# Differential attention: pair-wise hand-off of the inverse-RMS rows through DRAM, and placement of the saved-output reload in the last head

A Trainium2 kernel in raw Bass, reviewed for correctness before it was run.

## The reference

~~~python
import math
import jax, jax.numpy as jnp
from jax import lax
import numpy as np
D_MODEL = 1024
BATCH = 1
SEQ = 128
DEPTH = 2
DEC_BATCH = 1
DEC_SEQ = 1024
PAST_LEN = 128
GRID_W = 64
N_MIXERS = 2
N_DIFF_LAYERS = (DEPTH + 1) // 2
N_GQA_LAYERS = DEPTH // 2
DIFF_HEADS = 8
DIFF_HEAD_DIM = 64
DIFF_WIDTH = DIFF_HEADS * 2 * DIFF_HEAD_DIM
GQA_HEADS = 16
GQA_KV_HEADS = 4
GQA_GROUP = GQA_HEADS // GQA_KV_HEADS
GQA_HEAD_DIM = 64
GQA_Q_WIDTH = GQA_HEADS * GQA_HEAD_DIM
GQA_KV_WIDTH = GQA_KV_HEADS * GQA_HEAD_DIM
ROPE_DIM = 64
ROPE_THETA = 10000.0
D_FF = 2816
CONV_WIDTH = 3
Q_BLOCK = 128
NORM_EPS = 1e-6
N_MOD = 6
kernel_name = "hybrid_diffattn_gqa_convffn_dit_step"
def rms_norm(x, w):
    xf = x.astype(jnp.float32)
    y = xf * lax.rsqrt(jnp.mean(xf * xf, axis=-1, keepdims=True) + NORM_EPS)
    return (y * w.astype(jnp.float32)).astype(x.dtype)
def axial_rope_tables(n_tokens, dtype):
    n_rows = n_tokens // GRID_W
    row, col = jnp.meshgrid(jnp.arange(n_rows, dtype=jnp.float32),
                            jnp.arange(GRID_W, dtype=jnp.float32), indexing="ij")
    row, col = row.reshape(-1), col.reshape(-1)
    axis_dim = ROPE_DIM // 2
    inv_freq = ROPE_THETA ** (-jnp.arange(0, axis_dim, 2, dtype=jnp.float32) / axis_dim)
    ang_r = row[:, None] * inv_freq
    ang_c = col[:, None] * inv_freq
    ang = jnp.concatenate([ang_r, ang_r, ang_c, ang_c], axis=-1)
    return jnp.cos(ang).astype(dtype), jnp.sin(ang).astype(dtype)
def rotate_half_axial(x):
    a = ROPE_DIM // 2
    h = a // 2
    xr, xc = x[..., :a], x[..., a:]
    rh = lambda u: jnp.concatenate([-u[..., h:], u[..., :h]], axis=-1)
    return jnp.concatenate([rh(xr), rh(xc)], axis=-1)
def apply_rope(x, cos, sin):
    return x * cos + rotate_half_axial(x) * sin
def sweep_query_blocks(block_fn, q):
    *lead, s, d = q.shape
    nb = s // Q_BLOCK
    qb = jnp.moveaxis(q.reshape(*lead, nb, Q_BLOCK, d), -3, 0)
    out = lax.map(block_fn, qb)
    out = jnp.moveaxis(out, 0, -3)
    return out.reshape(*out.shape[:-3], s, out.shape[-1])
def diff_qkv(h, w_qkv, rope):
    b, s, _ = h.shape
    q, k, v = jnp.split(h @ w_qkv, 3, axis=-1)
    heads = lambda t: t.reshape(b, s, DIFF_HEADS, 2 * DIFF_HEAD_DIM).transpose(0, 2, 1, 3)
    q, k, v = heads(q), heads(k), heads(v)
    if rope is not None:
        cos, sin = rope
        def rot(t):
            t5 = t.reshape(b, DIFF_HEADS, s, 2, DIFF_HEAD_DIM)
            return apply_rope(t5, cos[:, None], sin[:, None]).reshape(t.shape)
        q, k = rot(q), rot(k)
    return q, k, v
def diff_attend(q, k, v, lam_params, lam_init, subln_w):
    lp = lam_params.astype(jnp.float32)
    lam = jnp.exp(jnp.sum(lp[0] * lp[1])) - jnp.exp(jnp.sum(lp[2] * lp[3])) + lam_init
    k1, k2 = k[..., :DIFF_HEAD_DIM], k[..., DIFF_HEAD_DIM:]
    scale = DIFF_HEAD_DIM ** -0.5
    def block(qb):
        q1, q2 = qb[..., :DIFF_HEAD_DIM], qb[..., DIFF_HEAD_DIM:]
        p1 = jax.nn.softmax(jnp.einsum("bhqd,bhkd->bhqk", q1, k1).astype(jnp.float32) * scale, axis=-1)
        p2 = jax.nn.softmax(jnp.einsum("bhqd,bhkd->bhqk", q2, k2).astype(jnp.float32) * scale, axis=-1)
        a = (p1 - lam * p2).astype(v.dtype)
        return jnp.einsum("bhqk,bhkd->bhqd", a, v)
    o = sweep_query_blocks(block, q)
    o = rms_norm(o, subln_w) * (1.0 - lam_init)
    b, nh, s, dv = o.shape
    return o.transpose(0, 2, 1, 3).reshape(b, s, nh * dv)
def gqa_qkv(h, w_qkv, q_norm_w, k_norm_w, rope):
    b, s, _ = h.shape
    qkv = h @ w_qkv
    q = qkv[..., :GQA_Q_WIDTH].reshape(b, s, GQA_KV_HEADS, GQA_GROUP, GQA_HEAD_DIM).transpose(0, 2, 3, 1, 4)
    k = qkv[..., GQA_Q_WIDTH:GQA_Q_WIDTH + GQA_KV_WIDTH].reshape(b, s, GQA_KV_HEADS, GQA_HEAD_DIM).transpose(0, 2, 1, 3)
    v = qkv[..., GQA_Q_WIDTH + GQA_KV_WIDTH:].reshape(b, s, GQA_KV_HEADS, GQA_HEAD_DIM).transpose(0, 2, 1, 3)
    q, k = rms_norm(q, q_norm_w), rms_norm(k, k_norm_w)
    if rope is not None:
        cos, sin = rope
        q, k = apply_rope(q, cos, sin), apply_rope(k, cos, sin)
    return q, k, v
def gqa_attend(q, k, v):
    scale = GQA_HEAD_DIM ** -0.5
    def block(qb):
        p = jax.nn.softmax(jnp.einsum("bhgqd,bhkd->bhgqk", qb, k).astype(jnp.float32) * scale, axis=-1)
        return jnp.einsum("bhgqk,bhkd->bhgqd", p.astype(v.dtype), v)
    o = sweep_query_blocks(block, q)
    b, hk, g, s, d = o.shape
    return o.transpose(0, 3, 1, 2, 4).reshape(b, s, hk * g * d)
def conv_ffn(h, w_up, conv_w, conv_b, w_down):
    u = h @ w_up
    s = u.shape[1]
    up = jnp.pad(u, ((0, 0), (1, 1), (0, 0)))
    u = up[:, :s] * conv_w[0] + up[:, 1:s + 1] * conv_w[1] + up[:, 2:s + 2] * conv_w[2] + conv_b
    g, val = jnp.split(u, 2, axis=-1)
    return (jax.nn.silu(g) * val) @ w_down
def adaln_params(cond, mod_w, mod_b):
    m = jax.nn.silu(cond) @ mod_w + mod_b
    return jnp.split(m[:, None, :], N_MOD, axis=-1)
def modulate(x, norm_w, shift, scale):
    return rms_norm(x, norm_w) * (1.0 + scale) + shift
def lambda_init(layer_idx):
    return 0.8 - 0.6 * math.exp(-0.3 * layer_idx)
def setup_inputs(seed: int = 0) -> dict:
    key = jax.random.key(seed)
    ks = jax.random.split(key, 25)
    nrm = lambda k, shape: jax.random.normal(k, shape, jnp.float32)
    dh2 = 2 * DIFF_HEAD_DIM
    return {
        "x_prompt": nrm(ks[0], (BATCH, SEQ, D_MODEL)),
        "x_sample": nrm(ks[1], (DEC_BATCH, DEC_SEQ, D_MODEL)),
        "cache_k_diff": nrm(ks[2], (DEC_BATCH, N_DIFF_LAYERS, DIFF_HEADS, PAST_LEN, dh2)),
        "cache_v_diff": nrm(ks[3], (DEC_BATCH, N_DIFF_LAYERS, DIFF_HEADS, PAST_LEN, dh2)),
        "cache_k_gqa": nrm(ks[4], (DEC_BATCH, N_GQA_LAYERS, GQA_KV_HEADS, PAST_LEN, GQA_HEAD_DIM)),
        "cache_v_gqa": nrm(ks[5], (DEC_BATCH, N_GQA_LAYERS, GQA_KV_HEADS, PAST_LEN, GQA_HEAD_DIM)),
        "c": nrm(ks[6], (DEC_BATCH, D_MODEL)),
        "c_ctx": nrm(ks[7], (D_MODEL,)),
        "mod_w": nrm(ks[8], (DEPTH, D_MODEL, N_MOD * D_MODEL)) * D_MODEL ** -0.5,
        "mod_b": nrm(ks[9], (DEPTH, N_MOD * D_MODEL)) * 0.02,
        "norm_attn": 1.0 + 0.05 * nrm(ks[10], (DEPTH, D_MODEL)),
        "norm_ffn": 1.0 + 0.05 * nrm(ks[11], (DEPTH, D_MODEL)),
        "w_qkv_diff": nrm(ks[12], (N_DIFF_LAYERS, D_MODEL, 3 * DIFF_WIDTH)) * D_MODEL ** -0.5,
        "w_o_diff": nrm(ks[13], (N_DIFF_LAYERS, DIFF_WIDTH, D_MODEL)) * DIFF_WIDTH ** -0.5,
        "lambda_diff": 0.1 * nrm(ks[14], (N_DIFF_LAYERS, 4, DIFF_HEAD_DIM)),
        "subln_diff": 1.0 + 0.05 * nrm(ks[15], (N_DIFF_LAYERS, dh2)),
        "w_qkv_gqa": nrm(ks[16], (N_GQA_LAYERS, D_MODEL, GQA_Q_WIDTH + 2 * GQA_KV_WIDTH)) * D_MODEL ** -0.5,
        "w_o_gqa": nrm(ks[17], (N_GQA_LAYERS, GQA_Q_WIDTH, D_MODEL)) * GQA_Q_WIDTH ** -0.5,
        "q_norm_gqa": 1.0 + 0.05 * nrm(ks[18], (N_GQA_LAYERS, GQA_HEAD_DIM)),
        "k_norm_gqa": 1.0 + 0.05 * nrm(ks[19], (N_GQA_LAYERS, GQA_HEAD_DIM)),
        "w_up": nrm(ks[20], (DEPTH, D_MODEL, 2 * D_FF)) * D_MODEL ** -0.5,
        "conv_w": nrm(ks[21], (DEPTH, CONV_WIDTH, 2 * D_FF)) * CONV_WIDTH ** -0.5,
        "conv_b": nrm(ks[22], (DEPTH, 2 * D_FF)) * 0.02,
        "w_down": nrm(ks[23], (DEPTH, D_FF, D_MODEL)) * D_FF ** -0.5,
        "final_norm": 1.0 + 0.05 * nrm(ks[24], (D_MODEL,)),
    }
def reference(x_prompt, x_sample, cache_k_diff, cache_v_diff, cache_k_gqa, cache_v_gqa, c, c_ctx,
              mod_w, mod_b, norm_attn, norm_ffn, w_qkv_diff, w_o_diff, lambda_diff, subln_diff,
              w_qkv_gqa, w_o_gqa, q_norm_gqa, k_norm_gqa, w_up, conv_w, conv_b, w_down, final_norm):
    def token_mixer(h, l, rope, ctx_kv):
        j = l // N_MIXERS
        if l % N_MIXERS == 0:
            q, k, v = diff_qkv(h, w_qkv_diff[j], rope)
            kk, vv = (k, v) if ctx_kv is None else (jnp.concatenate([ctx_kv[0], k], axis=2),
                                                     jnp.concatenate([ctx_kv[1], v], axis=2))
            o = diff_attend(q, kk, vv, lambda_diff[j], lambda_init(l), subln_diff[j])
            return o @ w_o_diff[j], k, v
        q, k, v = gqa_qkv(h, w_qkv_gqa[j], q_norm_gqa[j], k_norm_gqa[j], rope)
        kk, vv = (k, v) if ctx_kv is None else (jnp.concatenate([ctx_kv[0], k], axis=2),
                                                 jnp.concatenate([ctx_kv[1], v], axis=2))
        o = gqa_attend(q, kk, vv)
        return o @ w_o_gqa[j], k, v
    def layer(x, cond, l, rope, ctx_kv):
        sh_a, sc_a, g_a, sh_f, sc_f, g_f = adaln_params(cond, mod_w[l], mod_b[l])
        o, k, v = token_mixer(modulate(x, norm_attn[l], sh_a, sc_a), l, rope, ctx_kv)
        x = x + g_a * o
        f = conv_ffn(modulate(x, norm_ffn[l], sh_f, sc_f), w_up[l], conv_w[l], conv_b[l], w_down[l])
        return x + g_f * f, k, v
    xp = x_prompt
    kd, vd, kg, vg = [], [], [], []
    for l in range(DEPTH):
        xp, k, v = layer(xp, c_ctx[None, :], l, None, None)
        if l % N_MIXERS == 0:
            kd.append(k); vd.append(v)
        else:
            kg.append(k); vg.append(v)
    y_prompt = rms_norm(xp, final_norm)
    new_k_diff = jnp.stack(kd, axis=1)
    new_v_diff = jnp.stack(vd, axis=1)
    new_k_gqa = jnp.stack(kg, axis=1)
    new_v_gqa = jnp.stack(vg, axis=1)
    xs = x_sample
    rope = axial_rope_tables(xs.shape[1], xs.dtype)
    for l in range(DEPTH):
        j = l // N_MIXERS
        if l % N_MIXERS == 0:
            ctx_kv = (cache_k_diff[:, j], cache_v_diff[:, j])
        else:
            ctx_kv = (cache_k_gqa[:, j], cache_v_gqa[:, j])
        xs, _, _ = layer(xs, c, l, rope, ctx_kv)
    y_sample = rms_norm(xs, final_norm)
    return (y_prompt, y_sample, new_k_diff, new_v_diff, new_k_gqa, new_v_gqa)
_drawn_inputs = setup_inputs
def setup_inputs(seed=0):
    import zlib
    import numpy as np
    out = dict(_drawn_inputs(seed))
    spreads = {}
    factors = {'cache_k_gqa': 5.487, 'cache_v_gqa': 5.064, 'q_norm_gqa': 8.0, 'conv_b': 3.801}
    for name, (base, spread) in spreads.items():
        noise = np.random.default_rng([zlib.crc32(name.encode()), seed]).standard_normal(out[name].shape)
        drawn = base * np.exp(spread * noise) if base else spread * noise
        out[name] = __import__('jax').numpy.asarray(drawn.astype(out[name].dtype))
    for name, factor in factors.items():
        out[name] = (out[name] * factor).astype(out[name].dtype)
    return out
~~~

## The kernel before

This version read memory that it had not written, or went out of bounds:

~~~text
RuntimeError: Attempt to read data for sbuf tensor da_r (id: 64) accessed memory that's partially uninitialized
~~~

Parts that the change does not touch are left out, as marked.

~~~python
from collections import namedtuple
from contextlib import ExitStack
import numpy as np
import concourse.bass as bass
from concourse import mybir
F32 = mybir.dt.float32
F32R = mybir.dt.float32r
ALU = mybir.AluOpType
ACT = mybir.ActivationFunctionType
AX = mybir.AxisListType
P = 128
D = 1024
KC = D // P
NS = 1024
NP = 128
T = NS + NP
TT = T // P
NB = 384
NN = T // NB
PAST = 128
EPS = 1e-6
GRID_W = 64
HEADS = 8
DH = 64
SCALE = DH ** -0.5
KW = PAST + NS + NP
QT = NS // P
NKEY = PAST + NS
D_FF = 2816
FC = D_FF // P
GROUPS = FC // 2
PADT = NS + 1 + NP
WORK = 6
LAMBDA_INIT = 0.2
SH_A, SC_A, G_A, SH_F, SC_F, G_F = (KC * i for i in range(6))
NMOD = 6 * KC
# ... lines 37 to 45 left out
class Ring:
    def __init__(self, before, per_head, names, head):
        self.names = {n: i for i, n in enumerate(names)}
        assert len(self.names) == len(names)
        self.before, self.per_head, self.head = before, per_head, head
        self.index = 0 if head is None else head
# ... lines 52 to 83 left out
def build(nc, a):
# ... lines 85 to 87 left out
    with ctx:
        sb = lambda n, s, d=F32: ctx.enter_context(nc.sbuf_tensor(n, s, d))
        g.PS = ctx.enter_context(nc.psum_tensor("psum", [P, 8, 512], F32))
# ... lines 91 to 102 left out
        g.r_rows = nc.dram_tensor("r_rows", [2, 2, P], F32, kind="Internal").ap()
        g.x_save = nc.dram_tensor("x_save", [P, KC, T], F32, kind="Internal").ap()
# ... lines 105 to 108 left out
        g.oh_save = nc.dram_tensor("oh_save", [HEADS, P, T], F32, kind="Internal").ap()
        g.ol_save = nc.dram_tensor("ol_save", [HEADS, P, T], F32, kind="Internal").ap()
        with ExitStack() as s:
            g.x = s.enter_context(nc.sbuf_tensor("x_a", [P, KC, T], F32))
            phase_input(g)
        for layer in range(2):
            with ExitStack() as s:
                (phase_diff_attention, phase_gqa_attention)[layer](g)
            with ExitStack() as s:
                g.x = s.enter_context(nc.sbuf_tensor(f"x_{layer}", [P, KC, T], F32))
# ... lines 119 to 121 left out
PC_C, PC_CTX, PC_NA, PC_NF, PC_FIN, PC_SUB, PC_QN, PC_KN = 0, 8, 16, 32, 48, 56, 57, 58
PC_MB = P
PC_CW = 2 * P
PC_CB = PC_CW + 2 * 3 * 2 * FC
def scope(g, name, sbufs, sems, shared=None, reused=False):
    s = ExitStack()
    held = {n: s.enter_context(g.nc.sbuf_tensor(f"{name}_{n}", shape, dt)) for n, (shape, dt) in sbufs.items()}
    for n in sems.split():
        if reused:
            held[n] = g.nc.alloc_semaphore(name=f"{name}_{n}")
        elif shared is None:
            held[n] = s.enter_context(g.nc.semaphore(f"{name}_{n}"))
        else:
            if n not in shared:
                shared[n] = g.stack.enter_context(g.nc.semaphore(n))
# ... lines 137 to 150 left out
OUT_DMAS = (1, 4)
# ... lines 152 to 169 left out
OUT_LOADS = 16 * 2 * (HEADS - 1)
def load_outputs(g, sp, b):
    for k in range(HEADS - 1):
        sp.dma_start(g.Hh[:, k, :].bitcast(F32), g.oh_save[k]).then_inc(b.o_in, 16)
        sp.dma_start(g.Hl[:, k, :].bitcast(F32), g.ol_save[k]).then_inc(b.o_in, 16)
def store_output(g, pool, b, h, p, last, y, start):
    t0, n = PAIRS[p]
    pieces = 2 * (len(PAIRS) * h + p)
    cols = slice(t0 * P, (t0 + n) * P)
    y = y[:, 0:n * P]
    if last:
        hi, lo = g.Hh[:, HEADS - 1, cols], g.Hl[:, HEADS - 1, cols]
    else:
        hi, lo = b.yh[:, 0:n * P], b.yl[:, 0:n * P]
        pool.wait_ge(b.y_out, 16 * pieces + 16)
    pool.tensor_tensor(hi, y, g.one[:, :].to_broadcast([P, n * P]), ALU.mult).then_inc(b.y_split, 1)
    pool.wait_ge(b.y_split, pieces + start + 1)
    pool.tensor_tensor(lo, y, hi.bitcast(F32), ALU.subtract).then_inc(b.y_split, 1)
    if not last:
        pool.wait_ge(b.y_split, pieces + start + 2)
        for save, part in ((g.oh_save, hi), (g.ol_save, lo)):
            pool.dma_start(save[bass.ds(h, 1), :, cols].rearrange("o p t -> (o p) t"), part.bitcast(F32)).then_inc(b.y_out, 16)
def add_gated(g, dve, m, n, bank, gate):
    for lo, hi, cond in ((n * NB, min((n + 1) * NB, NS), 0), (max(n * NB, NS), (n + 1) * NB, 1)):
# ... lines 194 to 197 left out
WO_ORDER = [(m, n) for m in range(KC - 2) for n in range(NN)] + [(m, n) for n in range(NN) for m in (KC - 2, KC - 1)]
DN_ORDER = [(m, n) for n in range(NN) for m in range(KC)]
WO_END = {m: max(i for i, (mm, _) in enumerate(WO_ORDER) if mm == m) + 1 for m in range(KC)}
# ... lines 201 to 286 left out
HEAD_UNITS = [HEADS, 0]
AHEAD_BANKS = ((0, 2), (1, 3))
# ... lines 289 to 304 left out
def phase_input(g):
# ... lines 306 to 318 left out
    with stack, nc.Block() as block:
        @block.sync
        def _(sp):
            sp.wait_ge(b.zeroed, 1)
            R = b.rows
# ... lines 324 to 489 left out
def phase_trunk(g, layer):
# ... lines 491 to 500 left out
    DN = KC * NN
# ... lines 502 to 504 left out
    NEXT_UNITS = [("K", 0), ("Q", 0)]
# ... lines 506 to 850 left out
def phase_final(g):
    nc, a, PS = g.nc, g.a, g.PS
    b, stack = scope(g, "fin", {
        "w": ([P, D], F32), "sq": ([P, D], F32), "ss": ([P, TT], F32), "ms": ([P, TT], F32), "r": ([P, TT], F32),
        "y": ([P, 2, D], F32)}, "w_in xt sq_d ms_d r_d y_d y_out0 y_out1")
    y_out = [b.y_out0, b.y_out1]
    with stack, nc.Block() as block:
        @block.tensor
# ... lines 859 to 882 left out
        def _(dve):
# ... lines 884 to 888 left out
            for t in range(TT):
# ... lines 890 to 892 left out
                if t >= 2:
                    dve.wait_ge(y_out[t % 2], 16 * (t // 2))
                dve.scalar_tensor_tensor(two(b.y[:, t % 2, :]), tile(t), b.r[:, t:t + 1], two(b.w[:, :]), ALU.mult,
                                         ALU.mult).then_inc(b.y_d, 1)
        @block.sync
        def _(sp):
            for t in range(TT):
                sp.wait_ge(b.y_d, t + 1)
                dst = a.y_sample[0, t * P:(t + 1) * P, :] if t < QT else a.y_prompt[0, :, :]
                sp.dma_start(dst, b.y[:, t % 2, :]).then_inc(y_out[t % 2], 16)
            sp.wait_ge(b.y_out0, 16 * 5)
            sp.wait_ge(b.y_out1, 16 * 4)
def rope_swap(eng, dst, src, sem):
    for blk in range(4):
        for half in range(2):
            to, of = 32 * blk + 16 * half, 32 * blk + 16 * (1 - half)
            eng.dma_start(dst[to:to + 16, :], src[of:of + 16, :]).then_inc(sem, 16)
SWAP = 16 * 8
def rotate_step(step, link, dve, x, lo_part, hi_part, off, width, cos, sin, rot=None):
    s = slice(off, off + NS)
    rot = lo_part[:, s].bitcast(F32) if rot is None else rot
    if step == 0:
        link(dve.tensor_tensor(x[:, s], x[:, s], cos[:, :], ALU.mult))
    elif step == 1:
        link(dve.tensor_tensor(rot, rot, sin[:, :], ALU.mult))
    elif step == 2:
        link(dve.tensor_tensor(x[:, s], x[:, s], rot, ALU.add))
    elif step == 3:
        link(dve.tensor_copy(hi_part[:, 0:width], x[:, 0:width]))
    else:
        link(dve.tensor_tensor(lo_part[:, 0:width], x[:, 0:width], hi_part[:, 0:width].bitcast(F32), ALU.subtract))
ROPE_STEPS = 5
def banks(g, m, t):
    return g.PS[:, 3 * m:3 * m + 3, 0:NB] if t < QT else g.PS[:, 3 * m, 0:P]
def like_banks(row, t):
    return row.rearrange("p (n t) -> p n t", n=NN) if t < QT else row[:, 0:P]
def keys(t):
    return NKEY if t < QT else P
TILES = QT + 1
STEPS = TILES + 1
def groups_of(t):
    return [(0, 3), (3, 3), (6, 3)] if t < QT else [(0, 1)]
PAIRS = [(0, 2), (2, 2), (4, 2), (6, 2), (8, 1)]
def transposes(g, pe, bank, row, c0, n):
    for c in range(n):
        last = pe.transpose(g.PS[:, bank, c * P:(c + 1) * P], row[:, (c0 + c) * P:(c0 + c + 1) * P], g.ident[:, :])
    return last
def value_chunk(t0, c):
    return c if t0 < QT else KW // P - 1
def phase_diff_attention(g):
    nc, a, PS = g.nc, g.a, g.PS
    w = chunks(a.w_qkv_diff[0])
    b, stack = scope(g, "da", {
        "cos": ([P, NS], F32), "sin": ([P, NS], F32),
        "q": ([P, T], F32), "k": ([P, KW], F32), "vt": ([P, T], F32),
        "nqh": ([P, 2, T], F32R), "nql": ([P, 2, T], F32R), "nkh": ([P, 2, KW], F32R), "nkl": ([P, 2, KW], F32R),
        "rot": ([P, NS], F32), "mw": ([P, 2, 512], F32), "acc": ([P, 512], F32),
        "v": ([P, KW // P, P], F32), "e0": ([P, 2, NKEY], F32), "e1": ([P, NKEY], F32),
        "pt": ([P, TT, 2 * P], F32), "o": ([P, 2, 2 * P], F32), "sq": ([P, 2, 2 * P], F32), "y": ([P, 2, 2 * P], F32),
        "yh": ([P, 2 * P], F32R), "yl": ([P, 2 * P], F32R), "ck": ([P, P], F32),
        "nb": ([P, 2], F32), "l": ([P, 2], F32), "rl": ([P, 1], F32), "c2": ([P, 1], F32), "el": ([P, TT], F32),
        "ms": ([P, 5, 2], F32), "r": ([P, 5, 2], F32), "wsub": ([P, 1], F32)},
        "tab w_in w_hi w_lo free0 free1 ahead mw_in coef full s_mm nmax exp prob rope kswap qswap"
        " ck_in cv_in ko_out v_out r_d r_out r_in y_d y_out sub soft y_split wo_in0 wo_in1 wo_hi wo_lo o_in", reused=True)
    free = {WORK: b.free0, WORK + 1: b.free1}
    SLICES = 5
    mw = [b.mw[:, 0, :], b.mw[:, 1, :]] + [g.wr[:, 1, 4 * j:4 * j + 4, :].rearrange("p k n -> p (k n)") for j in range(2)]
    PROJ = [None, ("k", 1), ("k", 2), ("q", 0), ("q", 1), ("q", 2), ("v", 0), ("v", 1), ("v", 2)]
    PV_AT, ST_AT, Y_AT = {2: [0], 4: [1], 6: [2], 8: [3], 9: [4]}, {3: [0], 5: [1], 7: [2], 9: [3, 4]}, {5: [0], 7: [1], 9: [2]}
    K_ROPE, Q_ROPE = {4: (0, 1), 5: (2, 3), 6: (4,)}, {7: (0, 1, 2), 8: (3, 4)}
    W_HI_AT = {1: "q", 4: "v", 7: "k"}
    Y0 = 3
    def step_uses(h, s):
        ahead, ahead2 = h + 1 < HEADS, h + 2 < HEADS
        if s == 0:
            return [("vt", i) for i in range(3)]
        tiles = [("T", s - 1, i) for i in range(len(groups_of(s - 1)))]
        if s == STEPS - 1:
            last = tiles + [("PV", 4), ("ST", 3), ("ST", 4)] + [("W+",)] * ahead2
            return [("MT",)] * (h < SLICES) + last
        proj = [("W",) + PROJ[s]] if ahead else []
        u = proj + tiles if s == STEPS - 2 else tiles + proj
        u += [("PV", p) for p in PV_AT.get(s, [])]
        u += [("ST", p) for p in ST_AT.get(s, [])]
        if ahead and s in (2, 3):
            u += [("ck",) if s == 2 else ("ko",)]
        return [("M", s - 1)] * (h < SLICES) + u
    AHEAD = {("W", "k", 0): 0, ("W", "q", 0): 2, ("W", "k", 1): 1, ("W", "q", 1): 3}
    FIRST = [("W", "k", 2), ("ck",), ("ko",), ("W", "q", 2), ("W", "v", 0), ("W", "v", 1), ("W", "v", 2), ("W+",)]
    USES = [[u for s in range(STEPS) for u in step_uses(h, s)] for h in range(HEADS)]
    BEFORE = [len(FIRST) + sum(len(u) for u in USES[:h]) for h in range(HEADS)]
    DONE_BEFORE_LAST = BEFORE[HEADS - 1]
    UNIT = {"k": 0, "q": 1, "v": 2}
    COL = {"q": 0, "k": HEADS, "v": 2 * HEADS}
    Head = namedtuple("Head", "index odd")
    def load_slice(eng, h, k):
        s = h + 1
        rows = a.mod_w[s // 3, k * P:(k + 1) * P, mod_columns(s)]
        eng.dma_start(b.mw[:, :, :].rearrange("p j n -> p (j n)"), rows[:, 0:1024]).then_inc(b.mw_in, 16)
        eng.dma_start(g.wr[:, 1, :, :].rearrange("p k n -> p (k n)"), rows[:, 1024:2048]).then_inc(b.mw_in, 16)
    def heads(eng, first, body):
        first(Ring(0, 0, FIRST, None))
        for h in range(HEADS):
            body(Head(h, h % 2), Ring(BEFORE[h], 0, USES[h], 0), h + 1 < HEADS, h + 2 < HEADS)
    def after(h, n):
        return Head(h.index + n, (h.odd + n) % 2)
    HEAD0 = Head(0, 0)
    def slot(h, x):
        return unit(h, x) % 2
    def unit(h, x):
        return 3 * h.index + UNIT[x]
    with stack, nc.Block() as block:
        @block.sync
        def _(sp):
            def load_w(h, x):
                if unit(h, x) > 2:
                    sp.wait_ge(b.w_lo, unit(h, x) - 2)
                col = COL[x] + h.index
                sp.dma_start(g.wr[:, 0, :, :], w[:, :, col * P:(col + 1) * P]).then_inc(b.w_in, 16)
            def one(ap, h):
                return ap[0, 0, bass.ds(h.index, 1)].rearrange("o s d -> (o s) d")
            def cached_keys(h):
                if h.index:
                    sp.wait_ge(b.ko_out, 16 * h.index)
                sp.dma_start(b.ck[:, :], one(a.cache_k_diff, h)).then_inc(b.ck_in, 16)
            def new_keys(h, ring):
                ring.wait_read(sp, free, ("ko",))
                sp.dma_start(one(a.new_k_diff, h), b.ck[:, :]).then_inc(b.ko_out, 16)
            def swap_keys(h, ring):
                if h.index:
                    sp.wait_ge(b.rope, 2 * ROPE_STEPS * h.index)
                    ring.wait_read(sp, free, ("W", "k", 1))
                else:
                    sp.wait_ge(b.ahead, len(AHEAD))
                ring.wait_read(sp, free, ("W", "k", 2))
                rope_swap(sp, b.rot[:, :], b.k[:, PAST:NKEY], b.kswap)
            def swap_queries(h, ring):
                sp.wait_ge(b.rope, 2 * ROPE_STEPS * h.index + 3)
                if h.index:
                    ring.wait_read(sp, free, ("W", "q", 1))
                ring.wait_read(sp, free, ("W", "q", 2))
                rope_swap(sp, b.rot[:, :], b.q[:, 0:NS], b.qswap)
            def spread_out(h, p):
                n, done = PAIRS[p][1], len(PAIRS) * h.index + p
                sp.wait_ge(b.r_d, done + 1)
                if done >= 2:
                    sp.wait_ge(b.r_in, 16 * (done - 1))
                sp.dma_start(g.r_rows[done % 2].rearrange("i q -> q i"), b.r[:, p, :],
                             allow_slow_non_contiguous=True).then_inc(b.r_out, 16)
            def spread_in(h, p):
                n, done = PAIRS[p][1], len(PAIRS) * h.index + p
                sp.wait_ge(b.r_out, 16 * done + 16)
                sp.wait_ge(b.y_split, max(2 * (done - 1), 0) + Y0)
                sp.dma_start(b.y[:, done % 2, 0:n * P],
                             g.r_rows[done % 2, 0:n].rearrange("i q -> (i q)").partition_broadcast(P)).then_inc(b.r_in, 16)
            def spread(h, p):
                spread_out(h, p)
                spread_in(h, p)
            def spread_end(h):
                spread_out(h, 3)
                spread_out(h, 4)
                spread_in(h, 3)
                spread_in(h, 4)
            def first(ring):
                load_w(HEAD0, "v")
                cached_keys(HEAD0)
                sp.dma_start(b.cos[:, :], a.rope_cos).then_inc(b.tab, 16)
                swap_keys(HEAD0, ring)
                load_w(after(HEAD0, 1), "k")
                new_keys(HEAD0, ring)
                swap_queries(HEAD0, ring)
                load_w(after(HEAD0, 1), "q")
            def body(h, ring, ahead, ahead2):
                if not ahead:
                    sp.wait_ge(b.w_lo, 3 * HEADS - 2)
                    sp.wait_ge(b.full, DONE_BEFORE_LAST)
                    first_out_weights(g, sp, b, 0)
                if h.index:
                    sp.wait_ge(b.full, BEFORE[h.index - 1] + USES[h.index - 1].index(("PV", 4)) + 1)
                sp.wait_ge(b.v_out, 16 * h.index + 16)
                sp.dma_start(b.v[:, 0, :], one(a.cache_v_diff, h)).then_inc(b.cv_in, 16)
                ring.wait_read(sp, free, ("vt", 2))
                sp.dma_start(one(a.new_v_diff, h), b.v[:, KW // P - 1, :]).then_inc(b.v_out, 16)
                if not ahead:
                    for p in range(3):
                        spread(h, p)
                    sp.wait_ge(b.y_out, 32 * len(PAIRS) * (HEADS - 1) + 16)
                    load_outputs(g, sp, b)
                    spread_end(h)
                    return
                load_w(after(h, 1), "v")
                cached_keys(after(h, 1))
                swap_keys(after(h, 1), ring)
                spread(h, 0)
                if ahead2:
                    load_w(after(h, 2), "k")
                new_keys(after(h, 1), ring)
                spread(h, 1)
                swap_queries(after(h, 1), ring)
                spread(h, 2)
                if ahead2:
                    load_w(after(h, 2), "q")
                spread_end(h)
            heads(sp, first, body)
            sp.wait_ge(b.o_in, OUT_LOADS)
            sp.wait_ge(b.ko_out, 16 * HEADS)
            sp.wait_ge(b.v_out, 16 * HEADS + 16)
        @block.scalar
        def _(act):
            def w_hi(h, x):
                act.wait_ge(b.w_in, 16 * (unit(h, x) - 1))
                act.activation(g.wh[:, slot(h, x), :, :], g.wr[:, 0, :, :], ACT.Copy).then_inc(b.w_hi, 1)
            def copy_out(ring, use, dst, cols, parts=1, scale=1.0):
                act.wait_ge(b.full, ring.done(use))
                src = PS[:, ring.bank(use), 0:cols]
                act.activation(dst, src.rearrange("p (n t) -> p n t", n=parts) if parts > 1 else src, ACT.Copy, scale=scale)\
                    .then_inc(free[ring.bank(use)], 1)
            def project(ring, use, x, n):
                dst, off = {"k": (b.k, PAST), "q": (b.q, 0), "v": (b.vt, 0)}[x]
                dst, scale = dst[:, off + n * NB:off + (n + 1) * NB], SCALE if x == "q" else 1.0
                if ring is None:
                    act.activation(dst, PS[:, AHEAD[use], 0:NB], ACT.Copy, scale=scale).then_inc(b.ahead, 1)
                else:
                    copy_out(ring, use, dst, NB, scale=scale)
            def softmax(h, t):
                for m in range(2):
                    e = b.e0[:, t % 2, :] if m == 0 else b.e1[:, :]
                    act.wait_ge(b.nmax, 2 * (TILES * h.index + t) + m + 1)
                    act.activation(like_banks(e, t), banks(g, m, t), ACT.Exp, bias=b.nb[:, m:m + 1],
                                   accum_out=b.l[:, m:m + 1]).then_inc(b.exp, 1)
            def outputs(ring, h, p):
                n = PAIRS[p][1] * P
                if h.index or p >= 2:
                    act.wait_ge(b.y_d, len(PAIRS) * h.index + p - (1 if p else 0))
                act.wait_ge(b.full, ring.done(("PV", p)))
                act.activation(b.sq[:, p % 2, 0:n], PS[:, ring.bank(("PV", p)), 0:n], ACT.Square)
                copy_out(ring, ("PV", p), b.o[:, p % 2, 0:n], n)
            def others(ring, h, use):
                if use[0] == "PV":
                    outputs(ring, h, use[1])
                if use[0] == "W":
                    project(ring, use, *use[1:])
                if use[0] == "W+":
                    if h is None:
                        act.wait_ge(b.rope, ROPE_STEPS)
                    project(ring, use, "k", 0)
                if use[0] == "ck":
                    copy_out(ring, use, b.k[:, 0:PAST], P)
                if use[0] == "ko":
                    if h is not None:
                        act.wait_ge(b.ko_out, 16 * h.index + 16)
                    copy_out(ring, use, b.ck[:, :], P)
            def next_slice(ring, h, s):
                if ("M", s - 1) in step_uses(h.index, s) and (h.index, s) != (SLICES - 1, STEPS - 2):
                    act.wait_ge(b.full, ring.done(("M", s - 1)))
                    load_slice(act, h.index + (s == STEPS - 2), s % KC)
            def first(ring):
                load_slice(act, 0, 0)
                for use in AHEAD:
                    project(None, use, *use[1:])
                for use in FIRST:
                    others(ring, None, use)
                    if use == ("W", "k", 2):
                        w_hi(HEAD0, "v")
                    if use == ("W", "q", 2):
                        w_hi(after(HEAD0, 1), "k")
                softmax(HEAD0, 0)
            def body(h, ring, ahead, ahead2):
                for s in range(STEPS):
                    uses = [u for u in step_uses(h.index, s) if u[0] not in ("M", "MT")]
                    first_w = [u for u in uses[:1] if u[0] == "W"]
                    if first_w and 0 < s < TILES:
                        next_slice(ring, h, s)
                        softmax(h, s)
                    for use in uses:
                        if use in first_w:
                            others(ring, h, use)
                        if use[0] == "vt":
                            if use[1] == 0:
                                act.wait_ge(b.v_out, 16 * h.index + 16)
                            copy_out(ring, use, b.v[:, 1 + 3 * use[1]:4 + 3 * use[1], :], NB, 3)
                        if use[0] == "T":
                            t, (c0, n) = use[1], groups_of(use[1])[use[2]]
                            dst = b.pt[:, c0:c0 + n, (t % 2) * P:(t % 2 + 1) * P]
                            copy_out(ring, use, dst if n > 1 else dst[:, 0, :], n * P, n)
                    if not first_w and 0 < s < TILES:
                        next_slice(ring, h, s)
                        softmax(h, s)
                    for use in uses:
                        if use not in first_w and use[0] != "W+":
                            others(ring, h, use)
                    if ahead and s in (1, 4):
                        w_hi(after(h, 1), W_HI_AT[s])
                    if ahead2 and s == 7:
                        w_hi(after(h, 2), "k")
                    if not ahead and s in (2, 3):
                        if s == 2:
                            act.wait_ge(b.full, DONE_BEFORE_LAST)
                        first_out_weights_hi(g, act, b, 0, s - 2)
                if ahead:
                    softmax(after(h, 1), 0)
                if ahead2:
                    others(ring, h, ("W+",))
            heads(act, first, body)
        @block.gpsimd
        def _(pool):
            def w_lo(h, x):
                pool.wait_ge(b.w_hi, unit(h, x) - 1)
                pool.tensor_tensor(g.wl[:, slot(h, x), :, :], g.wr[:, 0, :, :], g.wh[:, slot(h, x), :, :].bitcast(F32),
                                   ALU.subtract).then_inc(b.w_lo, 1)
            def root(ring, p):
                n = PAIRS[p][1]
                ring.wait_read(pool, free, ("ST", p))
                pool.tensor_tensor(b.r[:, p, 0:n], b.ms[:, p, 0:n], g.half[:, 0:n], ALU.pow).then_inc(b.r_d, 1)
            def store(h, p):
                pool.wait_ge(b.y_d, len(PAIRS) * h.index + p + 1)
                store_output(g, pool, b, h.index, p, h.index == HEADS - 1, b.y[:, (h.odd + p) % 2, :], Y0)
            def first(ring):
                pool.memset(b.v[:, KW // P - 1, :], 0.0).then_inc(b.v_out, 16)
                for i in range(Y0):
                    pool.memset(b.y[:, 0, i:i + 1], 0.0).then_inc(b.y_split, 1)
                pool.dma_start(b.sin[:, :], a.rope_sin).then_inc(b.y_out, 16)
                w_lo(HEAD0, "v")
                w_lo(after(HEAD0, 1), "k")
            def body(h, ring, ahead, ahead2):
                for s in range(STEPS):
                    for p in ST_AT.get(s, []):
                        root(ring, p)
                    for p in Y_AT.get(s, []):
                        store(h, p)
                    if s == 1 and h.index:
                        for p in (3, 4):
                            store(after(h, -1), p)
# ... lines 1226 to 1232 left out
            for p in (3, 4):
                store(after(HEAD0, HEADS - 1), p)
            pool.wait_ge(b.y_split, 2 * len(PAIRS) * HEADS + Y0)
        @block.tensor
        def _(pe):
# ... lines 1238 to 1242 left out
            def do(ring, h, use):
# ... lines 1244 to 1280 left out
                elif what == "PV":
                    t0, n = PAIRS[use[1]]
                    if use[1] == 0:
                        pe.wait_ge(b.cv_in, 16 * h.index + 16)
                    evacuated = [("T", t, i) for t in range(t0, t0 + n) for i in range(len(groups_of(t)))]
                    evacuated = [u for u in evacuated if ring.bank(u) != bank]
                    if evacuated:
# ... lines 1288 to 1292 left out
                elif what == "ST":
                    p = use[1]
                    ring.wait_read(pe, free, ("PV", p))
                    for i in range(PAIRS[p][1]):
                        last = pe.matmul(out[:, i:i + 1], b.sq[:, p % 2, i * P:(i + 1) * P], g.ones_v[:, :], start=True, stop=True)
                last.then_inc(b.full, 1)
# ... lines 1299 to 1312 left out
            def first(ring):
                for use in FIRST:
                    do(ring, HEAD0, use)
                pe.wait_ge(b.ahead, len(AHEAD))
                scores_by_rows(HEAD0, 0)
            def body(h, ring, ahead, ahead2):
# ... lines 1319 to 1333 left out
        def _(dve):
# ... lines 1335 to 1346 left out
            dve.wait_ge(b.tab, 16)
            dve.wait_ge(b.y_out, 16)
            dve.tensor_scalar(b.wsub[:, :], g.par[:, PC_SUB:PC_SUB + 1], 1.0 - LAMBDA_INIT, None, ALU.mult).then_inc(b.sub, 1)
            dve.wait_ge(b.sub, 1)
# ... lines 1351 to 1362 left out
            def mean_square(ring, p):
                (t0, n), use = PAIRS[p], ("ST", p)
                dve.wait_ge(b.full, ring.done(use))
                dve.tensor_tensor(b.ms[:, p, 0:n], b.el[:, t0:t0 + n], PS[:, ring.bank(use), 0:n], ALU.add)\
                    .then_inc(free[ring.bank(use)], 1)
            def normalise(ring, h, p):
                n, done = PAIRS[p][1] * P, len(PAIRS) * h.index + p
                if ring is not None:
                    ring.wait_read(dve, free, ("PV", p))
# ... lines 1372 to 1438 left out
PAIR_AT = {2: 0, 4: 1, 6: 2, 8: 3, 9: 4}
# ... lines 1440 to 1449 left out
def gqa_transposes(j, s):
    return [("T", j, s - 1, m, i) for m in range(2) for i in range(len(groups_of(s - 1)))] if s else []
def gqa_projects(j, s):
    return [u for u in gqa_previous(j, s) if u[0] != "QS"]
# ... lines 1454 to 1460 left out
def gqa_place(use):
    if use[0] == "T":
        if use[2] == QT:
            return "CF"[use[3]]
        return use[4] if use[3] == 0 else "CFC"[use[4]]
    return "C" if use[0] == "PV" and use[2] == len(PAIRS) - 1 else "F"
class Places:
    def __init__(self, uses):
# ... lines 1469 to 1486 left out
def phase_gqa_attention(g):
    nc, a, PS = g.nc, g.a, g.PS
    b, stack = scope(g, "ga", {
# ... lines 1490 to 1495 left out
        "tab w_in0 w_in1 w_hi w_lo free0 free1 full free2 free3 free4 ahead side sq_d ck_in ck_d cv_in ko_d v_st k_st ms_d r_d normed kswap swap rope"
        " s_mm mx nmax exp rl_d pv_out y_d y_split y_out wq_d wo_in0 wo_in1 wo_hi wo_lo o_in")
    free = {"F": b.free0, "C": b.free1, 0: b.free2, 1: b.free3, 2: b.free4}
    w_in = [b.w_in0, b.w_in1]
# ... lines 1500 to 1506 left out
    UNITS = [("K", 0), ("Q", 0), ("K", 1), ("V", 0), ("V", 1)] + [("Q", j) for j in range(1, HEADS)]
    unit = {x: i for i, x in enumerate(UNITS)}
    FIRST = [("K", 0, 2), ("Q", 0, 2), ("K", 1, 0), ("K", 1, 1), ("K", 1, 2),
             ("V", 0, 0), ("V", 0, 1), ("V", 0, 2), ("V", 1, 0), ("vt", 0, 0), ("vt", 0, 1), ("vt", 0, 2), ("V", 1, 1), ("V", 1, 2),
             ("vt", 1, 0), ("vt", 1, 1), ("vt", 1, 2)]
    AHEAD = [u for n in range(2) for u in (("K", 0, n), ("Q", 0, n))]
    AHEAD_BANK = {("K", 0, 0): 3, ("Q", 0, 0): 5, ("K", 0, 1): 4, ("Q", 0, 1): 7}
    ring = Places([(u, "FC"[i % 2]) for i, u in enumerate(FIRST)]
                  + [(u, gqa_place(u)) for j in range(HEADS) for s in range(STEPS) for u in gqa_transposes(j, s) + gqa_filler(j, s)])
    SIDE = {u: i + 1 for i, u in enumerate(["ck", "KS0", "KB0", "QS0", "KS1", "ko0", "KB1", "ko1"])}
    ROPE_END = {("K", 0): 5, ("Q", 0): 10, ("K", 1): 15}
    ROPE_END.update({("Q", j): 15 + 5 * j for j in range(1, HEADS)})
    ROPE_AT = {4: (0,), 6: (1, 2), 8: (3, 4)}
    MEAN = {("K", 0): 1, ("Q", 0): 2, ("K", 1): 3}
# ... lines 1521 to 1524 left out
    with stack, nc.Block() as block:
        @block.sync
        def _(sp):
# ... lines 1528 to 1537 left out
            def swap_queries(j):
                if j == 0:
                    sp.wait_ge(b.ahead, len(AHEAD))
                else:
                    ring.wait_read(sp, free, ("Q", j, 1))
# ... lines 1543 to 1573 left out
            for j in range(HEADS):
                if j + 3 < HEADS:
                    load_w(("Q", j + 3))
                if j + 1 < HEADS:
                    swap_queries(j + 1)
            sp.wait_ge(b.w_lo, len(UNITS) - 2)
            sp.wait_ge(b.full, ring.done(("Q", HEADS - 1, NN - 1)))
            first_out_weights(g, sp, b, 1)
            sp.wait_ge(b.y_out, 32 * len(PAIRS) * (HEADS - 1) + 16)
            load_outputs(g, sp, b)
            sp.wait_ge(b.o_in, OUT_LOADS)
            sp.wait_ge(b.k_st, 16 * 4)
            sp.wait_ge(b.v_st, 16 * 4)
        @block.scalar
        def _(act):
# ... lines 1589 to 1628 left out
            def softmax(j, t):
                for m in range(2):
                    if t:
                        act.wait_ge(b.full, ring.done(("T", j, t - 1, m, len(groups_of(t - 1)) - 1)))
                    elif j:
                        act.wait_ge(b.full, ring.done(("T", j - 1, QT, m, 0)))
# ... lines 1635 to 1637 left out
            def filler_out(use):
                if use[0] == "Q":
                    queries_out(*use[1:])
                if use[0] == "PV":
                    j, p = use[1:]
                    n, done = PAIRS[p][1] * P, len(PAIRS) * j + p
                    act.wait_ge(b.full, ring.done(use))
                    if done:
# ... lines 1646 to 1676 left out
            for j in range(HEADS):
                for s in range(STEPS):
# ... lines 1679 to 1695 left out
                    if j == HEADS - 1 and s in (2, 4):
                        first_out_weights_hi(g, act, b, 1, s // 2 - 1)
            filler_out(("PV", HEADS - 1, len(PAIRS) - 1))
        @block.gpsimd
        def _(pool):
# ... lines 1701 to 1713 left out
            def store(j, p):
                done = len(PAIRS) * j + p
                pool.wait_ge(b.y_d, done + 1)
                store_output(g, pool, b, j, p, j == HEADS - 1, b.y[:, done % 2, :], 0)
            pool.dma_start(b.sin[:, :], a.rope_sin).then_inc(b.y_out, 16)
            w_lo(("K", 1))
            root(("K", 0))
# ... lines 1721 to 1725 left out
            for j in range(HEADS):
                for s in range(STEPS):
# ... lines 1728 to 1734 left out
                    if j == HEADS - 1 and s in (2, 4):
                        first_out_weights_lo(g, pool, b, s // 2 - 1)
            store(HEADS - 1, len(PAIRS) - 1)
            pool.wait_ge(b.y_split, 2 * len(PAIRS) * HEADS)
        @block.tensor
        def _(pe):
# ... lines 1741 to 1799 left out
            def weighted_values(j, p):
                use, (t0, n) = ("PV", j, p), PAIRS[p]
                out = ring.bank(g, use)
                ring.wait_free(pe, free, use)
                pe.wait_ge(b.rl_d, len(PAIRS) * j + p + 1)
                for i in range(n):
                    broadcast_heads(g, pe, out[:, BC0 + i * P:BC0 + (i + 1) * P], b.rl[:, i, :])
# ... lines 1807 to 1823 left out
            last.then_inc(b.side, 1)
            pe.wait_ge(b.ahead, len(AHEAD))
            project(("Q", 0), 2)
            mean_squares(PS[:, 0, 0:2 * TT], ksq, 2 * NN - 1).then_inc(b.side, 1)
# ... lines 1828 to 1851 left out
            for j in range(HEADS):
                for s in range(STEPS):
# ... lines 1854 to 1858 left out
                    if s == TILES and j + 1 < HEADS:
                        scores(j + 1, 0)
                    for use in gqa_transposes(j, s)[len(front):]:
                        tile_transposes(use)
                    for use in gqa_filler(j, s):
# ... lines 1864 to 1871 left out
        def _(dve):
# ... lines 1873 to 1905 left out
            def sums(j, p):
                t0, n = PAIRS[p]
                dve.wait_ge(b.exp, 2 * (TILES * j + t0 + n))
                dve.reciprocal(b.rl[:, 0:n, :], b.l[:, t0 % 4:t0 % 4 + n, :]).then_inc(b.rl_d, 1)
            def divide(j, p):
                n, done = PAIRS[p][1] * P, len(PAIRS) * j + p
                ring.wait_read(dve, free, ("PV", j, p))
                if done >= 2:
# ... lines 1914 to 1916 left out
            dve.wait_ge(b.tab, 16)
            dve.wait_ge(b.y_out, 16)
            key_guard(0)
            normal_keys(0)
# ... lines 1921 to 1929 left out
            for j in range(HEADS):
                for s in range(STEPS):
# ... lines 1932 to 1954 left out
                    if j + 1 < HEADS and s in ROPE_AT:
                        rope(("Q", j + 1), ROPE_AT[s])
            divide(HEADS - 1, len(PAIRS) - 1)
INPUTS = ["x_prompt", "x_sample", "cache_k_diff", "cache_v_diff", "cache_k_gqa", "cache_v_gqa", "c", "c_ctx", "mod_w",
          "mod_b", "norm_attn", "norm_ffn", "w_qkv_diff", "w_o_diff", "lambda_diff", "subln_diff", "w_qkv_gqa",
          "w_o_gqa", "q_norm_gqa", "k_norm_gqa", "w_up", "conv_w", "conv_b", "w_down", "final_norm"]
OUTPUTS = {"y_prompt": (1, NP, D), "y_sample": (1, NS, D), "new_k_diff": (1, 1, 8, NP, P), "new_v_diff": (1, 1, 8, NP, P),
           "new_k_gqa": (1, 1, 4, NP, DH), "new_v_gqa": (1, 1, 4, NP, DH)}
def kernel(**inputs):
# ... lines 1964 to 1968 left out
    tensors = {n: nc.dram_tensor(n, v.shape, F32, kind="ExternalInput").ap() for n, v in arrays.items()}
    for n, shape in OUTPUTS.items():
        tensors[n] = nc.dram_tensor(n, shape, F32, kind="ExternalOutput").ap()
# ... lines 1972 to 1975 left out
~~~

## The change

The inverse-RMS column of each query-tile pair goes through the DRAM scratch `r_rows` and comes back broadcast to all partitions in `b.y`. The outgoing copy is now cut to the pair's own `n` tiles, so the one-tile pair sends only the column that was computed. In the last head, the reload of the seven saved head outputs into `Hh`/`Hl` moves ahead of the spreads. That overlaps the large transfer with the head's remaining work instead of placing it before the final pairs.

~~~diff
--- before.py
+++ after.py
@@ -1036,9 +1036,9 @@
                 n, done = PAIRS[p][1], len(PAIRS) * h.index + p
                 sp.wait_ge(b.r_d, done + 1)
                 if done >= 2:
                     sp.wait_ge(b.r_in, 16 * (done - 1))
-                sp.dma_start(g.r_rows[done % 2].rearrange("i q -> q i"), b.r[:, p, :],
+                sp.dma_start(g.r_rows[done % 2, 0:n].rearrange("i q -> q i"), b.r[:, p, 0:n],
                              allow_slow_non_contiguous=True).then_inc(b.r_out, 16)
             def spread_in(h, p):
                 n, done = PAIRS[p][1], len(PAIRS) * h.index + p
                 sp.wait_ge(b.r_out, 16 * done + 16)
@@ -1073,12 +1073,12 @@
                 sp.dma_start(b.v[:, 0, :], one(a.cache_v_diff, h)).then_inc(b.cv_in, 16)
                 ring.wait_read(sp, free, ("vt", 2))
                 sp.dma_start(one(a.new_v_diff, h), b.v[:, KW // P - 1, :]).then_inc(b.v_out, 16)
                 if not ahead:
+                    sp.wait_ge(b.y_out, 32 * len(PAIRS) * (HEADS - 1) + 16)
+                    load_outputs(g, sp, b)
                     for p in range(3):
                         spread(h, p)
-                    sp.wait_ge(b.y_out, 32 * len(PAIRS) * (HEADS - 1) + 16)
-                    load_outputs(g, sp, b)
                     spread_end(h)
                     return
                 load_w(after(h, 1), "v")
                 cached_keys(after(h, 1))
~~~

## The check

The check is the build for the chip, then a run in the instruction-level simulator with its race detector on. The run must end, and the outputs must be finite and agree with the reference within bounds. The ways it can end:

A. it passes
B. a data race: two accesses to the same memory (SBUF, PSUM or DRAM) that nothing orders, a PSUM bank conflict among them
C. a semaphore race: a wait that different increments can meet, or an increment or clear that is not ordered with a wait and can change what the wait sees
D. deadlock or hang: instructions wait on each other for ever, whether the build finds the cycle, the simulator stops, or the run times out
E. NaN or inf turns up in an output or on the way
F. wrong values: finite, but they differ from the reference by more than the check allows
G. a read of memory that was never written or still holds another tile's data, or an access out of bounds
H. the build refuses the kernel: no space, an operand or instruction that the hardware rules do not allow, or a check of the builder such as low-precision accumulation
I. the chip stops the program with an error

## The review, before the run

**The uninitialised read.** `PAIRS[4]` is `(8, 1)`, and `root` writes `b.r[:, p, 0:n]`, so `b.r[:, 4, 1]` is never written. The new source `b.r[:, p, 0:n]` and destination `g.r_rows[done % 2, 0:n].rearrange("i q -> q i")` are both [128, n]. `spread_in` reads only `0:n`. This fault is closed.

**The moved `load_outputs`.**
- Count: `y_out` gets 16 from the sine load and 32 for each of 35 pieces, 1136 in all. The wait is `32 * 5 * 7 + 16` = 1136. Nothing increments it later, because the last head saves no pieces. Every `oh_save`/`ol_save` write has therefore landed.
- `Hh`/`Hl` reuse: head 7 has no "W" use, and `sp.wait_ge(b.full, DONE_BEFORE_LAST)` covers all earlier projections. The pool writes only slice 7, the loads only slices 0 to 6.
- Deadlock: the wait needs `store(6, 3)` and `store(6, 4)`, which the pool runs at s = 1. Their spreads were issued in the previous trip of SP. The first spread of head 7 needs `root` at s = 3, later in the same pool stream, so no cycle appears.
- `o_in`: 14 DMAs of 16 give 224 = `OUT_LOADS`.

**`r_rows` reuse.** `spread_out` of `done` waits for `r_d >= done + 1` and then for `r_in >= 16 * (done - 1)`, and the two together mean that the read of `done - 2` is over. Within a head from p = 2 on, the ACT wait on `y_d` before `b.sq` already implies this through `r_d`. Safe.

**`b.y` reuse.** `spread_in` waits for `y_split >= 2 * (done - 1) + 3`, so piece `done - 2` has been split. Safe.

**`r_out` in `spread_end`.** This deserves the least trust. Pairs 0 to 2 use `spread`: one outgoing DMA, then a wait for its whole count. `spread_end` issues `spread_out(h, 3)` and `spread_out(h, 4)` before `spread_in(h, 3)`.

In head 0, `r_out` stands at 48 after pair 2. Both DMAs add 16 to the same semaphore, for a possible 80. `spread_in(h, 3)` then waits `16 * done + 16` = 64.

Nothing completes the pair 3 DMA before the pair 4 DMA starts. The latter waits for `r_d >= 5` and `r_in >= 48`. `r_d` comes from `root(4)`, directly after `root(3)` at s = 9, and `r_in >= 48` concerns pair 2. Neither passes through `r_out`. The 64 can thus be met by pair 4's 16 increments, or by a mix of both.

The Trainium skill's page on DMA bandwidth and descriptors says that completion is not FIFO per issuing engine, and that two in-flight DMAs sharing a semaphore can let a wait through early. The read of `r_rows[1, 0:2]` would then be unordered with its write.

Elsewhere the kernel avoids this: `phase_final` alternates `y_out0` and `y_out1`, and the output weights use `wo_in0` and `wo_in1`. All other visible DMA waits take the full total or have one transfer in flight.

The earlier run stopped at the pair 4 outgoing DMA of head 0, just before this wait, so its failure says nothing about it. Waiting for both outgoing copies, or separate semaphores, would close it.

**`r_in` for pairs 3 and 4.** Both incoming DMAs can also be in flight together. Whether the DVE wait covers both is in lines not shown, so this is a second doubt of the same kind.

**Numerics.** The arithmetic is unchanged. The narrowed copy removes only a column nobody reads.

The main way to pass is a detector that treats transfers from one queue as completing in order.

Chances: A 31%, B 11%, C 46%, D 4%, E 1%, F 3%, G 2%, H 1%, I 1%.

Forecast: C.

## The result

The version failed with a semaphore race.

~~~text
SemaphoreRace: SP (I-820) waits for semaphore $122 da_r_out >= 64, which can be met by SP (I-815) (incremented it to 64) and also by SP (I-818) (incremented it to 80): on hardware the wait may pass after either.
~~~

## The repair

A later version passed the same check. Against the failing version:

~~~diff
--- before.py
+++ after.py
@@ -1043,22 +1043,20 @@
                 n, done = PAIRS[p][1], len(PAIRS) * h.index + p
                 sp.wait_ge(b.r_out, 16 * done + 16)
                 sp.wait_ge(b.y_split, max(2 * (done - 1), 0) + Y0)
                 sp.dma_start(b.y[:, done % 2, 0:n * P],
                              g.r_rows[done % 2, 0:n].rearrange("i q -> (i q)").partition_broadcast(P)).then_inc(b.r_in, 16)
             def spread(h, p):
                 spread_out(h, p)
                 spread_in(h, p)
             def spread_end(h):
-                spread_out(h, 3)
-                spread_out(h, 4)
-                spread_in(h, 3)
-                spread_in(h, 4)
+                spread(h, 3)
+                spread(h, 4)
             def first(ring):
                 load_w(HEAD0, "v")
                 cached_keys(HEAD0)
                 sp.dma_start(b.cos[:, :], a.rope_cos).then_inc(b.tab, 16)
                 swap_keys(HEAD0, ring)
                 load_w(after(HEAD0, 1), "k")
                 new_keys(HEAD0, ring)
                 swap_queries(HEAD0, ring)
                 load_w(after(HEAD0, 1), "q")
~~~

## Why

**The fault.** It sits in `spread_end`, which the change did not touch:

`spread_out(h, 3)`, `spread_out(h, 4)`, `spread_in(h, 3)`, `spread_in(h, 4)`.

Each `spread_out` starts one DMA into `r_rows` with `.then_inc(b.r_out, 16)`. Each `spread_in` waits with `sp.wait_ge(b.r_out, 16 * done + 16)`, where `done` is `len(PAIRS) * h.index + p`.

**The arithmetic, head 0.** `spread(h, 0)` to `spread(h, 2)` each issue one outgoing copy and wait for its whole count: 16, 32, 48. Pair 3's copy is the fourth and takes the total to 64. Pair 4's is the fifth and takes it to 80.

The wait in `spread_in(h, 3)` has `done` = 3, so it asks for 64. No other trip asks for that value. The message's `da_r_out >= 64` is therefore this wait, I-815 is pair 3's copy and I-818 is pair 4's.

**Why either can meet it.** SP issues pair 4's copy after pair 3's, but does not first wait for pair 3's to finish. Its two waits are `r_d >= 5` and `r_in >= 48`. The first comes from `root`, which computes the rows on the pool. The second counts the incoming copies of pairs 0 to 2. Neither requires pair 3's outgoing copy to have landed.

Both copies can thus be in flight while the semaphore climbs from 48. A value of 64 may be pair 3's 16 increments, pair 4's, or a mix. The wait is meant to guard the read of `g.r_rows[1, 0:2]`, and it does not prove that pair 3's data is there.

**Why it appeared only now.** The earlier version had the same four lines. It read `b.r[:, p, :]`, and only pair 4 has a column that `root` does not write. Its first such copy, in head 0, comes just before the wait for 64. The narrowed source removed that stop, and the next fault showed.

**The repair.** `spread(h, 3)` followed by `spread(h, 4)` puts `spread_in(h, 3)` before `spread_out(h, 4)` in SP's own stream. SP passes the wait for 64 before it issues pair 4's copy, so only pair 3 can supply that count. The wait for 80 then has only pair 4's copy outstanding. The next head's first copy is issued after that wait.

This is a cure: the count now identifies one transfer. The price is that pair 4's outgoing copy no longer overlaps pair 3's. Waiting for 80 before both incoming copies, or using a semaphore per row buffer, should also cure the `r_out` wait (not run).

**What has nothing to do with it.** The narrowed `b.r[:, p, 0:n]` and `r_rows[done % 2, 0:n]`, and the earlier `load_outputs`, remain in the version that passed. The `load_outputs` move affects only the last head, while the message concerns head 0.

**What is not settled.** The incoming copies of pairs 3 and 4 share `r_in`, and no visible line after the repair waits on `r_in` for pair 3's before pair 4's is issued. The repaired version passed, but the vector engine's wait is in lines left out. How often the chip would actually go wrong is not shown.

## On a chip

It could do harm on a chip: the wait may pass before all of pair 3's rows have landed, and `b.y` would then receive some of the factors that an earlier pair left in the same `r_rows` buffer, giving finite but wrong values without an error. This rests on the Trainium skill's page "DMA: Bandwidth & Descriptors", which reports stale partitions when two DMAs in flight share a semaphore, and on the code. No chip run is shown.

## The review in hindsight

The forecast was right in letter and cause. The deciding step was to compare `spread_end` with `spread`, count `r_out` to 48 before the pair 3 copy, and ask what holds back the pair 4 copy: "Neither passes through `r_out`." The tool's 64 and 80 are the numbers that it worked out.

It also looked beyond the changed lines. It saw that the earlier run had stopped just before this wait and so had not exercised it. It found the narrowed copy and the moved `load_outputs` safe, and both remain in the version that passed.

The second doubt, over `r_in` for pairs 3 and 4, was left open and tied to lines not shown. The repaired version passed with the visible `r_in` waits and increments unchanged, though it issues pair 3's incoming copy before pair 4's outgoing one. That doubt did not become a fault in that version; for the failing order it is not settled.

## What to carry to other kernels

When several DMAs increment one semaphore, list for each wait which transfers may be in flight at that moment. If the count is below the total of all issued so far and more than one of them can supply it, the wait does not tell which has landed. Issue order on one queue is no substitute: wait out the first transfer, wait for the total of all issued so far, or give each in-flight buffer its own semaphore. After a change that removes an early failure, also read the unchanged code that follows the old stopping point, because the run that stopped there did not test it.
